# A change to a kernel

A Trainium2 kernel in Tile. Each change is traced through the code before it is run; then its result is given, and at the end why.

## The inputs

From the reference program:

~~~python
D_MODEL = 1024
BATCH = 1
SEQ = 256
DEPTH = 2
D_MIX = D_MODEL
D_RG = D_MIX // 2
RG_BLOCKS = 8
RG_BLOCK_W = D_RG // RG_BLOCKS
CONV_W = 4
RG_C = 8.0
GLA_HEADS = 4
GLA_VD = D_MIX - D_RG
GLA_KD = GLA_VD // 2
GLA_DK = GLA_KD // GLA_HEADS
GLA_DV = GLA_VD // GLA_HEADS
GLA_RANK = 16
GLA_TAU = 16.0
GLA_CHUNK = 64
D_IN = 2 * D_RG + 2 * GLA_KD + 2 * GLA_VD + GLA_RANK
D_FF = 2816
N_EXPERTS = 8
TOP_K = 2
N_DENSE = (DEPTH + 1) // 2
N_MOE = DEPTH // 2
EPS = 1e-6
kernel_name = "hybrid_rglru_gla_moe_adaln_trunk"
_drawn_inputs = setup_inputs
def setup_inputs(seed: int = 0) -> dict:
    key = jax.random.key(seed)
    ks = jax.random.split(key, 32)
    def nrm(k, shape, scale):
        return scale * jax.random.normal(k, shape, jnp.float32)
    a0 = jax.random.uniform(ks[13], (DEPTH, D_RG), jnp.float32, 0.9, 0.999)
    a_root = a0 ** (1.0 / RG_C)
    rg_lambda = jnp.log(a_root) - jnp.log1p(-a_root)
    return {
        "x": nrm(ks[0], (BATCH, SEQ, D_MODEL), 1.0),
        "c": nrm(ks[1], (BATCH, D_MODEL), 1.0),
        "ada_w": nrm(ks[2], (DEPTH, D_MODEL, 6 * D_MODEL), 0.5 * D_MODEL ** -0.5),
        "ada_b": nrm(ks[3], (DEPTH, 6 * D_MODEL), 0.01),
        "norm_mix_g": 1.0 + nrm(ks[4], (DEPTH, D_MODEL), 0.05),
        "norm_ffn_g": 1.0 + nrm(ks[5], (DEPTH, D_MODEL), 0.05),
        "w_in": nrm(ks[6], (DEPTH, D_MODEL, D_IN), D_MODEL ** -0.5),
        "rg_conv_w": nrm(ks[7], (DEPTH, CONV_W, D_RG), CONV_W ** -0.5),
        "rg_conv_b": nrm(ks[8], (DEPTH, D_RG), 0.01),
        "rg_wa": nrm(ks[9], (DEPTH, RG_BLOCKS, RG_BLOCK_W, RG_BLOCK_W), RG_BLOCK_W ** -0.5),
        "rg_ba": nrm(ks[10], (DEPTH, D_RG), 0.01),
        "rg_wx": nrm(ks[11], (DEPTH, RG_BLOCKS, RG_BLOCK_W, RG_BLOCK_W), RG_BLOCK_W ** -0.5),
        "rg_bx": nrm(ks[12], (DEPTH, D_RG), 0.01),
        "rg_lambda": rg_lambda,
        "gla_wg2": nrm(ks[14], (DEPTH, GLA_RANK, GLA_KD), GLA_RANK ** -0.5),
        "gla_bg": nrm(ks[15], (DEPTH, GLA_KD), 0.1),
        "gla_norm_g": 1.0 + nrm(ks[16], (DEPTH, GLA_DV), 0.05),
        "w_out": nrm(ks[17], (DEPTH, D_MIX, D_MODEL), D_MIX ** -0.5),
        "ffn_w1": nrm(ks[18], (N_DENSE, D_MODEL, D_FF), D_MODEL ** -0.5),
        "ffn_w3": nrm(ks[19], (N_DENSE, D_MODEL, D_FF), D_MODEL ** -0.5),
        "ffn_w2": nrm(ks[20], (N_DENSE, D_FF, D_MODEL), D_FF ** -0.5),
        "router_w": nrm(ks[21], (N_MOE, D_MODEL, N_EXPERTS), D_MODEL ** -0.5),
        "moe_w1": nrm(ks[22], (N_MOE, N_EXPERTS, D_MODEL, D_FF), D_MODEL ** -0.5),
        "moe_w3": nrm(ks[23], (N_MOE, N_EXPERTS, D_MODEL, D_FF), D_MODEL ** -0.5),
        "moe_w2": nrm(ks[24], (N_MOE, N_EXPERTS, D_FF, D_MODEL), D_FF ** -0.5),
        "final_g": 1.0 + nrm(ks[25], (D_MODEL,), 0.05),
    }
def setup_inputs(seed=0):
    import zlib
    import numpy as np
    out = dict(_drawn_inputs(seed))
    spreads = {}
    factors = {'rg_conv_b': 4.403, 'rg_ba': 64.0, 'rg_bx': 44.518, 'gla_bg': 3.915, 'gla_norm_g': 3.926}
    for name, (base, spread) in spreads.items():
        noise = np.random.default_rng([zlib.crc32(name.encode()), seed]).standard_normal(out[name].shape)
        drawn = base * np.exp(spread * noise) if base else spread * noise
        out[name] = __import__('jax').numpy.asarray(drawn.astype(out[name].dtype))
    for name, factor in factors.items():
        out[name] = (out[name] * factor).astype(out[name].dtype)
    return out
~~~

## The kernel

This version passes the check below. Parts that the changes do not touch are left out, as marked.

~~~python
from contextlib import ExitStack
import concourse.bass as bass
import concourse.tile as tile
from concourse import mybir
from concourse._compat import with_exitstack
from concourse.masks import make_identity
F32 = mybir.dt.float32
F32R = mybir.dt.float32r
I32 = mybir.dt.int32
AF = mybir.ActivationFunctionType
ALU = mybir.AluOpType
AX = mybir.AxisListType
PSUM = bass.MemoryType.PSUM
P = 128
SEQ, D, DEPTH = 256, 1024, 2
NT = SEQ // P
KD = D // P
DFF = 2816
KF = DFF // P
NE = 8
EPS = 1e-6
TAU = 16.0
RAW_BUFS = 6
SPLIT_BUFS = 5
_COLS = {}
def _plan_cols():
    off = 0
    for name, n in (
        ("nmg", 16), ("nfg", 16), ("cT", 8), ("convw", 32), ("convb", 8), ("ba", 8),
        ("bx", 8), ("lam", 8), ("bg", 4), ("glag", 2), ("rw", 64),
    ):
        _COLS[name] = (off, n)
        off += n
    return off
NCOLS = _plan_cols()
# ... lines 36 to 57 left out
):
    nc = tc.nc
    pe, dve, act, pool = nc.tensor, nc.vector, nc.scalar, nc.gpsimd
    cst = ctx.enter_context(tc.tile_pool(name="cst", bufs=1))
    wk = ctx.enter_context(tc.tile_pool(name="wk", bufs=2))
    rawp = ctx.enter_context(tc.tile_pool(name="rawp", bufs=RAW_BUFS))
    splp = ctx.enter_context(tc.tile_pool(name="splp", bufs=SPLIT_BUFS))
    psa = ctx.enter_context(tc.tile_pool(name="psa", bufs=4, space=PSUM))
    psb = ctx.enter_context(tc.tile_pool(name="psb", bufs=2, space=PSUM))
    psm = ctx.enter_context(tc.tile_pool(name="psm", bufs=2, space=PSUM))
    uid = [0]
    def nm(s):
        uid[0] += 1
        return f"{s}{uid[0]}"
    def pa():
        return psa.tile([P, 512], F32, tag="a", name=nm("pa"))
    def pb():
        return psb.tile([P, 512], F32, tag="b", name=nm("pb"))
    def pm():
        return psm.tile([P, 512], F32, tag="m", name=nm("pm"))
    def const(shape, dt, name):
        return cst.tile(shape, dt, tag=name, name=name)
    def load(ap):
        t = rawp.tile([P, 2048], F32, tag="raw", name=nm("raw"))
        nc.sync.dma_start(t[:], ap)
        return t
    def split(src, n=1024):
        hi = splp.tile([P, 1024], F32R, tag="whi", name=nm("whi"))
        lo = splp.tile([P, 1024], F32R, tag="wlo", name=nm("wlo"))
        act.activation(hi[:, :n], src, AF.Copy)
        dve.tensor_tensor(lo[:, :n], src, hi[:, :n].bitcast(F32), op=ALU.subtract)
        return hi, lo
    def mm3(ps, l_hi, l_lo, r_hi, r_lo, first, last):
        pe.matmul(ps, l_hi, r_hi, start=first, stop=False)
        pe.matmul(ps, l_hi, r_lo, start=False, stop=False)
        pe.matmul(ps, l_lo, r_hi, start=False, stop=last)
# ... lines 94 to 97 left out
    def col(name, i, n=1):
        o = _COLS[name][0] + i
        return cv[:, o:o + n]
    ident = const([P, P], F32, "ident")
# ... lines 102 to 108 left out
    cs = const([P, KD], F32, "cs")
    act.activation(cs[:], col("cT", 0, 8), AF.Silu)
    cact = const([P, KD, 32], F32, "cact")
    dve.tensor_copy(cact[:], cs[:].unsqueeze(2).to_broadcast([P, KD, 32]))
    lam = col("lam", 0, 8)
    spc = const([P, 8], F32, "spc")
    nspc = const([P, 8], F32, "nspc")
    e_ = const([P, 8], F32, "sp_e")
    s_ = const([P, 8], F32, "sp_s")
    q_ = const([P, 8], F32, "sp_q")
    act.activation(e_[:], lam, AF.Abs)
    act.activation(e_[:], e_[:], AF.Exp, scale=-1.0)
    dve.tensor_scalar(s_[:], e_[:], 2.0, None, op0=ALU.add)
    dve.reciprocal(s_[:], s_[:])
    dve.tensor_tensor(s_[:], s_[:], e_[:], op=ALU.mult)
    dve.tensor_tensor(q_[:], s_[:], s_[:], op=ALU.mult)
    dve.memset(e_[:], 1.0 / 19.0)
    for k in range(8, -1, -1):
        dve.tensor_tensor(e_[:], e_[:], q_[:], op=ALU.mult)
        dve.tensor_scalar(e_[:], e_[:], 1.0 / (2 * k + 1), None, op0=ALU.add)
    dve.tensor_tensor(e_[:], e_[:], s_[:], op=ALU.mult)
    dve.tensor_scalar(s_[:], lam, -1.0, 0.0, op0=ALU.mult, op1=ALU.max)
    dve.scalar_tensor_tensor(s_[:], e_[:], 2.0, s_[:], op0=ALU.mult, op1=ALU.add)
    dve.tensor_scalar(spc[:], s_[:], 8.0, None, op0=ALU.mult)
    dve.tensor_scalar(nspc[:], s_[:], -8.0, None, op0=ALU.mult)
    keep = const([P, SEQ], F32, "keep")
    pool.memset(keep[:], 1.0)
    pool.memset(keep[:].rearrange("p (c i) -> p c i", i=64)[:, :, 0:1], 0.0)
    cmf = const([P, P], F32, "cmf")
    pool.memset(cmf[:], 1.0)
    pool.affine_select(cmf[:], cmf[:], pattern=[[1, P]], compare_op=ALU.is_ge, fill=0.0,
                       base=0, channel_multiplier=-1)
    pool.memset(cmf[0:64, 64:128], 0.0)
    cmask = const([P, P], I32, "cmask")
    dve.tensor_copy(cmask[:], cmf[:])
    def transpose(o, i):
        pe.transpose(o, i, ident[:i.shape[0], :i.shape[0]])
    gate_m = const([P, D], F32, "gate_m")
    gate_f = const([P, D], F32, "gate_f")
    mod = {}
    def ada_group(layer, g):
        bias = wk.tile([P, 512], F32, tag="abias", name=nm("abias"))
        for j in range(4):
            o = g * 2048 + j * 512
            act.dma_start(bias[32 * j:32 * j + 32, :],
                          ada_b[layer:layer + 1, o:o + 512].to_broadcast([32, 512]))
        ps = pb()
        for k in range(KD):
            w = load(ada_w[layer, k * P:(k + 1) * P, g * 2048:(g + 1) * 2048])
            for j in range(4):
                pe.matmul(ps[32 * j:32 * j + 32, :], cact[:, k, :], w[:, j * 512:(j + 1) * 512],
                          start=(k == 0), stop=(k == KD - 1))
        row = wk.tile([P, 512], F32, tag="arow", name=nm("arow"))
        dve.tensor_tensor(row[:], ps[:], bias[:], op=ALU.add)
        kinds = (("sh_m", "sc_m"), ("gt_m", "sh_f"), ("sc_f", "gt_f"))[g]
        if any(kd[:2] != "gt" for kd in kinds):
            tp = pm()
            tv = tp[:].rearrange("p (b j) -> p b j", b=4)
            for b in range(4):
                transpose(tv[:, b, :], row[:, b * P:(b + 1) * P])
            for v, kd in enumerate(kinds):
                if kd[:2] == "gt":
                    continue
                m = cst.tile([P, KD], F32, tag=f"{kd}{layer}", name=f"{kd}{layer}")
                for jj in range(2):
                    c0 = 32 * (2 * v + jj)
                    dve.tensor_copy(m[:, 4 * jj:4 * jj + 4].unsqueeze(2), tv[:, :, c0:c0 + 1])
                if kd[:2] == "sc":
                    gn = col("nmg" if kd == "sc_m" else "nfg", 8 * layer, 8)
                    dve.scalar_tensor_tensor(m[:], m[:], 1.0, gn, op0=ALU.add, op1=ALU.mult)
                mod[kd, layer] = m
        for v, kd in enumerate(kinds):
            if kd[:2] != "gt":
                continue
            dst = gate_m if kd == "gt_m" else gate_f
            for jj in range(2):
                c0 = 32 * (2 * v + jj)
                bp = pm()
                pe.matmul(bp[:], ident[:, c0:c0 + 1].to_broadcast([P, P]), row[:], start=True, stop=True)
                act.activation(dst[:, jj * 512:(jj + 1) * 512], bp[:], AF.Copy)
    def rms(dst):
        ss = wk.tile([P, NT], F32, tag="ss", name=nm("ss"))
        for b in range(NT):
            act.activation(dst[:, b, :], xs[:, b, :], AF.Square, accum_out=ss[:, b:b + 1])
        dve.tensor_scalar(ss[:], ss[:], 1.0 / D, EPS, op0=ALU.mult, op1=ALU.add)
        rs = wk.tile([P, NT], F32, tag="rs", name=nm("rs"))
        pool.tensor_tensor(rs[:], ss[:], mhalf[:, :NT], op=ALU.pow)
        for b in range(NT):
            dve.tensor_scalar(dst[:, b, :], xs[:, b, :], rs[:, b:b + 1], None, op0=ALU.mult)
    def modulated(xn, a, b, use):
        for k in range(0, KD, 2):
            tp = pm()
            tv = tp[:].rearrange("p (k t) -> p k t", k=2)
            for kk in range(2):
                for t in range(NT):
                    transpose(tv[:, kk, t * P:(t + 1) * P], xn[:, t, (k + kk) * P:(k + kk + 1) * P])
            h = wk.tile([P, 2, SEQ], F32, tag="h32", name=nm("h32"))
            for kk in range(2):
                act.activation(h[:, kk, :], tv[:, kk, :], AF.Identity,
                               bias=b[:, k + kk:k + kk + 1], scale=a[:, k + kk:k + kk + 1])
            use(k, h)
    def hi_lo_into(hi, lo):
        def use(k, h):
            dve.tensor_copy(hi[:, k:k + 2, :], h[:])
            dve.tensor_tensor(lo[:, k:k + 2, :], h[:], hi[:, k:k + 2, :].bitcast(F32), op=ALU.subtract)
        return use
    def wide(tag):
        return cst.tile([P, KD, SEQ], F32R, tag=tag, name=nm(tag))
    def stationary_pair(ps, unit, h_hi, h_lo):
        parts = [split(unit[:, 0:1024]), split(unit[:, 1024:2048])]
        pv = ps.rearrange("p (b t) -> p b t", b=2)
        for b in range(2):
            for k in range(KD):
                hi, lo = parts[k // 4]
                o = (k % 4) * 256 + b * P
                wh, wl = hi[:, o:o + P], lo[:, o:o + P]
                pe.matmul(pv[:, b, :], wh, h_hi[:, k, :], start=(k == 0), stop=False)
                pe.matmul(pv[:, b, :], wh, h_lo[:, k, :], start=False, stop=False)
                pe.matmul(pv[:, b, :], wl, h_hi[:, k, :], start=False, stop=(k == KD - 1))
        return pv
    def residual(units, kt, l_hi, l_lo, gate):
        acc = [[pb(), pb()], [pa(), pa()]]
        n = 2 * len(units)
        for u, ap in enumerate(units):
            w = load(ap)
            for i in range(2):
                k = kt(2 * u + i)
                hi, lo = split(w[:, i * 1024:(i + 1) * 1024])
                for t in range(NT):
                    for c in range(2):
                        mm3(acc[t][c][:], l_hi[:, k, t * P:(t + 1) * P], l_lo[:, k, t * P:(t + 1) * P],
                            hi[:, c * 512:(c + 1) * 512], lo[:, c * 512:(c + 1) * 512],
                            2 * u + i == 0, 2 * u + i == n - 1)
        for t in range(NT):
            for c in range(2):
                s = slice(c * 512, (c + 1) * 512)
                y = wk.tile([P, 512], F32, tag="y", name=nm("y"))
                dve.tensor_tensor(y[:], acc[t][c][:], gate[:, s], op=ALU.mult)
                dve.tensor_tensor(xs[:, t, s], xs[:, t, s], y[:], op=ALU.add)
    def mixer(layer, before_out):
        xn = cst.tile([P, NT, D], F32, tag="xn", name=nm("xn"))
        rms(xn)
        h_hi, h_lo = wide("wide_hi"), wide("wide_lo")
        modulated(xn, mod["sc_m", layer], mod["sh_m", layer], hi_lo_into(h_hi, h_lo))
        with tc.tile_pool(name=f"mix{layer}", bufs=1) as mp:
            def mt(shape, name, dt=F32):
                return mp.tile(shape, dt, tag=name, name=f"{name}{layer}")
            bda, bdx = mt([P, 4, P], "bda"), mt([P, 4, P], "bdx")
            for bd, w in ((bda, wa), (bdx, wx)):
                pool.memset(bd[:], 0.0)
                for p in range(2):
                    act.dma_start(bd[64 * p:64 * p + 64, :, 64 * p:64 * p + 64],
                                  w[layer, p::2].rearrange("g d e -> d g e"))
            wg = mt([16, 256], "wg")
            act.dma_start(wg[:], wg2[layer])
            fw = mt([P, P], "fw")
            act.dma_start(fw[:], winf[layer])
            fhi, flo = mt([P, P], "fhi", F32R), mt([P, P], "flo", F32R)
            act.activation(fhi[:], fw[:], AF.Copy)
            dve.tensor_tensor(flo[:], fw[:], fhi[:].bitcast(F32), op=ALU.subtract)
            ps = pa()
# ... lines 270 to 279 left out
            for b in range(2):
                bgc = col("bg", 2 * layer + b)
                act.activation(ya[:, b, :], pv[:, b, :], AF.Abs, bias=bgc)
                dve.tensor_scalar(lf[:, b, :], pv[:, b, :], bgc, 0.0, op0=ALU.add, op1=ALU.min)
            act.activation(ya[:], ya[:], AF.Exp, scale=-1.0)
            act.activation(ya[:], ya[:], AF.Ln, bias=one[:])
            dve.tensor_tensor(lf[:], lf[:], ya[:], op=ALU.subtract)
            for b in range(2):
                dve.tensor_tensor_scan(cum[:, b, :], keep[:], lf[:, b, :], 0.0, op0=ALU.mult, op1=ALU.add)
            def chunks(t):
                return t[:].rearrange("p b (c i) -> p (b c) i", i=64)
            e1, e2, e3, e4 = (mt([P, 2, SEQ], f"e{i}") for i in range(4))
            cc = chunks(cum)
            dve.tensor_tensor(chunks(ya), cc, cc[:, :, 31:32].to_broadcast([P, 8, 64]), op=ALU.subtract)
            dve.tensor_tensor(chunks(lf), cc, cc[:, :, 63:64].to_broadcast([P, 8, 64]), op=ALU.subtract)
            act.activation(e1[:], ya[:], AF.Exp, scale=1.0 / TAU)
            act.activation(e2[:], ya[:], AF.Exp, scale=-1.0 / TAU)
            act.activation(e3[:], lf[:], AF.Exp, scale=-1.0 / TAU)
            act.activation(e4[:], cum[:], AF.Exp, scale=1.0 / TAU)
            dec = mt([P, 8], "dec")
            dve.tensor_copy(dec[:].unsqueeze(2), chunks(e4)[:, :, 63:64])
            ps = pa()
            pv = stationary_pair(ps[:], load(win[layer, 0]), h_hi, h_lo)
            dve.tensor_tensor(e2[:], e2[:], pv, op=ALU.mult)
            dve.tensor_tensor(e3[:], e3[:], pv, op=ALU.mult)
            kloc, kend = e2, e3
            ps = pa()
            pv = stationary_pair(ps[:], load(win[layer, 1]), h_hi, h_lo)
            dve.scalar_tensor_tensor(e1[:], e1[:], 0.125, pv, op0=ALU.mult, op1=ALU.mult)
            dve.scalar_tensor_tensor(e4[:], e4[:], 0.125, pv, op0=ALU.mult, op1=ALU.mult)
            qloc, qint = e1, e4
            tp = pm()
            tv = tp[:].rearrange("p (t b c) -> p t b c", t=2, b=2)
            for t in range(NT):
                for b in range(2):
                    transpose(tv[:, t, b, :], kend[:, b, t * P:(t + 1) * P])
            kn = mt([P, 2, 2, P], "ya")
            act.activation(kn[:], tv, AF.Copy)
            st = mt([P, 2, 4, P], "st")
            pool.memset(st[:], 0.0)
            sc = [pm(), pm()]
            for b in range(2):
                for t in range(NT):
                    for h in range(2):
                        r = slice(64 * h, 64 * h + 64)
                        pe.matmul(sc[h][:].rearrange("p (n i) -> p n i", n=4)[:, 2 * b + t, :],
                                  kloc[r, b, t * P:(t + 1) * P], qloc[r, b, t * P:(t + 1) * P],
                                  start=True, stop=True)
            for h in range(2):
                dve.copy_predicated(st[:, h], cmask[:].unsqueeze(1).to_broadcast([P, 4, P]),
                                    sc[h][:].rearrange("p (n i) -> p n i", n=4))
            xp = mt([P, 4, SEQ + 4], "xp")
            pool.memset(xp[:, :, 0:3], 0.0)
            u = mt([P, 4, SEQ], "u")
            for i in range(2):
                ps = pa()
                pv = stationary_pair(ps[:], load(win[layer, 2 + i]), h_hi, h_lo)
                act.activation(xp[:, 2 * i:2 * i + 2, 3:3 + SEQ], pv, AF.Copy)
                for g in (2 * i, 2 * i + 1):
                    cw = lambda tap: col("convw", 16 * layer + 4 * tap + g)
                    dve.tensor_scalar(u[:, g, :], xp[:, g, 0:SEQ], cw(0), col("convb", 4 * layer + g),
                                      op0=ALU.mult, op1=ALU.add)
                    for tap in range(1, 4):
                        dve.scalar_tensor_tensor(u[:, g, :], xp[:, g, tap:tap + SEQ], cw(tap), u[:, g, :],
                                                 op0=ALU.mult, op1=ALU.add)
            r_, i_ = mt([P, 4, SEQ], "r_"), mt([P, 4, SEQ], "i_")
            for dst, bd, bn in ((r_, bda, "ba"), (i_, bdx, "bx")):
                for i in range(2):
                    ps = pa()
                    pv = ps[:].rearrange("p (b t) -> p b t", b=2)
                    for b in range(2):
                        g = 2 * i + b
                        pe.matmul(pv[:, b, :], bd[:, g, :], u[:, g, :], start=True, stop=True)
                    for b in range(2):
                        g = 2 * i + b
                        act.activation(dst[:, g, :], pv[:, b, :], AF.Sigmoid, bias=col(bn, 4 * layer + g))
            th = mt([P, 4, SEQ + 4], "xp")[:, :, :SEQ]
            for g in range(4):
                act.activation(th[:, g, :], r_[:, g, :], AF.Tanh, scale=spc[:, 4 * layer + g:4 * layer + g + 1])
            for g in range(4):
                act.activation(r_[:, g, :], r_[:, g, :], AF.Exp, scale=nspc[:, 4 * layer + g:4 * layer + g + 1])
            dve.tensor_tensor(u[:], u[:], i_[:], op=ALU.mult)
            act.activation(i_[:], r_[:], AF.Square)
            dve.scalar_tensor_tensor(th, i_[:], 1.0, th, op0=ALU.add, op1=ALU.mult)
            act.activation(th, th, AF.Sqrt)
            dve.memset(th[:, :, 0:1], 1.0)
            dve.tensor_tensor(u[:], u[:], th, op=ALU.mult)
            for g in range(4):
                dve.tensor_tensor_scan(i_[:, g, :], r_[:, g, :], u[:, g, :], 0.0, op0=ALU.mult, op1=ALU.add)
            def natural(u0, dst, func):
                ps = [pa(), pa()]
                for i in range(2):
                    w = load(win[layer, u0 + i])
                    for j in range(2):
                        hi, lo = split(w[:, j * 1024:(j + 1) * 1024])
                        for kk in range(2):
                            k = 4 * i + 2 * j + kk
                            s = slice(kk * 512, (kk + 1) * 512)
                            for t in range(NT):
                                ts_ = slice(t * P, (t + 1) * P)
                                mm3(ps[t][:], h_hi[:, k, ts_], h_lo[:, k, ts_], hi[:, s], lo[:, s],
                                    k == 0, k == KD - 1)
                for t in range(NT):
                    act.activation(dst[:, t, :], ps[t][:], func)
            vg = cst.tile([P, NT, D], F32, tag="xn", name=nm("vg"))
            v, gl = vg[:, :, 0:512], vg[:, :, 512:1024]
            natural(4, v, AF.Copy)
            ups = [pm(), pm()]
            uv = [t_[:].rearrange("p (c b e) -> p c b e", c=2, b=2) for t_ in ups]
            for c in range(3):
                t, r = c // 2, slice(64 * (c % 2), 64 * (c % 2) + 64)
                for b in range(2):
                    for h in range(2):
                        pe.matmul(uv[c % 2][64 * h:64 * h + 64, c // 2, b, :],
                                  kn[r, t, b, 64 * h:64 * h + 64],
                                  v[r, t, (2 * b + h) * P:(2 * b + h + 1) * P], start=True, stop=True)
            sta = mt([P, 4, 2, P], "sta")
            pool.memset(sta[:, 0], 0.0)
            dve.tensor_copy(sta[:, 1], uv[0][:, 0])
            for c in range(1, 3):
                for b in range(2):
                    dve.scalar_tensor_tensor(sta[:, c + 1, b, :], sta[:, c, b, :], dec[:, 4 * b + c:4 * b + c + 1],
                                             uv[c % 2][:, c // 2, b, :], op0=ALU.mult, op1=ALU.add)
            gg = mt([P, 4, SEQ], "gg")
            for i in range(2):
                ps = pa()
                pv = stationary_pair(ps[:], load(win[layer, 6 + i]), h_hi, h_lo)
                act.activation(gg[:, 2 * i:2 * i + 2, :], pv, AF.Gelu_apprx_tanh)
            ops = [pm(), pm()]
            ov = [o[:].rearrange("p (t b e) -> p t b e", t=2, b=2) for o in ops]
            for h in range(2):
                r = slice(64 * h, 64 * h + 64)
                for t in range(NT):
                    for b in range(2):
                        for c in (2 * t, 2 * t + 1):
                            pe.matmul(ov[h][64 * (c % 2):64 * (c % 2) + 64, t, b, :],
                                      qint[r, b, c * 64:(c + 1) * 64], sta[r, c, b, :],
                                      start=True, stop=False)
                        pe.matmul(ov[h][:, t, b, :], st[:, h, 2 * b + t, :],
                                  v[:, t, (2 * b + h) * P:(2 * b + h + 1) * P], start=False, stop=True)
            on = mt([P, NT, 4, P], "on")
            onp = on[:].rearrange("p t (b h) e -> p h t b e", h=2)
# ... lines 422 to 430 left out
            for h in range(2):
                for t in range(NT):
                    dve.tensor_tensor(onp[:, h, t], ov[h][:, t],
                                      rsv[:, h, t].unsqueeze(2).to_broadcast([P, 2, P]), op=ALU.mult)
            natural(8, gl, AF.Silu)
            onf = on[:].rearrange("p t h e -> p t (h e)")
            dve.tensor_tensor(onf, onf, gl, op=ALU.mult)
            m_hi, m_lo = wide("wide_hi"), wide("wide_lo")
            dve.tensor_tensor(gg[:], gg[:], i_[:], op=ALU.mult)
            act.activation(m_hi[:, 0:4, :], gg[:], AF.Copy)
            dve.tensor_tensor(m_lo[:, 0:4, :], gg[:], m_hi[:, 0:4, :].bitcast(F32), op=ALU.subtract)
            gcol = col("glag", layer)
            for b in range(2):
                tp = pm()
                tv = tp[:].rearrange("p (h t) -> p h t", h=2)
                for h in range(2):
                    for t in range(NT):
                        transpose(tv[:, h, t * P:(t + 1) * P], on[:, t, 2 * b + h, :])
                o = slice(4 + 2 * b, 6 + 2 * b)
                act.activation(m_hi[:, o, :], tv, AF.Copy, scale=gcol)
                dve.scalar_tensor_tensor(m_lo[:, o, :], tv, gcol, m_hi[:, o, :].bitcast(F32),
                                         op0=ALU.mult, op1=ALU.subtract)
            before_out()
            residual([wout[layer, i] for i in range(4)], lambda k: k, m_hi, m_lo, gate_m)
    def dense(layer):
        xn = cst.tile([P, NT, D], F32, tag="xn", name=nm("xn"))
        rms(xn)
        h_hi, h_lo = wide("wide_hi"), wide("wide_lo")
        modulated(xn, mod["sc_f", layer], mod["sh_f", layer], hi_lo_into(h_hi, h_lo))
        with tc.tile_pool(name="ffn", bufs=1) as fp:
            a_hi = fp.tile([P, KF, SEQ], F32R, tag="a_hi", name="a_hi")
            a_lo = fp.tile([P, KF, SEQ], F32R, tag="a_lo", name="a_lo")
            for u in range(11):
                p1, p3 = pa(), pa()
                stationary_pair(p1[:], load(f1[u]), h_hi, h_lo)
                s = wk.tile([P, 512], F32, tag="s", name=nm("s"))
                act.activation(s[:], p1[:], AF.Silu)
                stationary_pair(p3[:], load(f3[u]), h_hi, h_lo)
                dve.tensor_tensor(s[:], s[:], p3[:], op=ALU.mult)
                o = slice(2 * u, 2 * u + 2)
                sv = s[:].rearrange("p (b t) -> p b t", b=2)
                act.activation(a_hi[:, o, :], sv, AF.Copy)
                dve.tensor_tensor(a_lo[:, o, :], sv, a_hi[:, o, :].bitcast(F32), op=ALU.subtract)
            residual([f2[i] for i in range(11)], lambda k: k, a_hi, a_lo, gate_f)
    def experts(layer):
        A, B = mod["sc_f", layer], mod["sh_f", layer]
        xn = cst.tile([P, NT, D], F32, tag="xn", name=nm("xn"))
        rms(xn)
        ep = ctx.enter_context(tc.tile_pool(name="moe", bufs=1))
        def et(shape, name, dt=F32, bufs=1):
            return ep.tile(shape, dt, tag=name, name=nm(name), bufs=bufs)
        lg = pa()
        def route(k, h):
            for kk in range(2):
                pe.matmul(lg[:NE, :SEQ], col("rw", 8 * (k + kk), 8), h[:, kk, :],
                          start=(k + kk == 0), stop=(k + kk == KD - 1))
        modulated(xn, A, B, route)
        lgs = et([NE, SEQ], "lgs")
        act.activation(lgs[:], lg[:NE, :SEQ], AF.Copy)
        tp = pm()
        tv = tp[:, :NT * NE].rearrange("p (t e) -> p t e", t=NT)
        for t in range(NT):
# ... lines 493 to 500 left out
        for t in range(NT):
# ... lines 502 to 505 left out
            dve.tensor_tensor(eq_[:, t], eq_[:, t], tri8[:], op=ALU.mult)
        dve.tensor_tensor(gt_[:], gt_[:], eq_[:], op=ALU.add)
        rank = et([P, NT, NE], "rank")
        dve.tensor_reduce(rank[:], gt_[:], axis=AX.X, op=ALU.add)
        sel = et([P, NT, NE], "sel")
        dve.tensor_scalar(sel[:], rank[:], 2.0, None, op0=ALU.is_lt)
        mx = et([P, NT], "mx")
        dve.tensor_reduce(mx[:], l[:], axis=AX.X, op=ALU.max)
        gates = et([P, NT, NE], "gates")
        dve.tensor_tensor(gates[:], l[:], mx[:].unsqueeze(2).to_broadcast([P, NT, NE]), op=ALU.subtract)
        act.activation(gates[:], gates[:], AF.Exp)
        dve.tensor_tensor(gates[:], gates[:], sel[:], op=ALU.mult)
        den = et([P, NT], "den")
        dve.tensor_reduce(den[:], gates[:], axis=AX.X, op=ALU.add)
        dve.reciprocal(den[:], den[:])
        dve.tensor_tensor(gates[:], gates[:], den[:].unsqueeze(2).to_broadcast([P, NT, NE]), op=ALU.mult)
        tri = et([P, P], "tri")
        pool.memset(tri[:], 1.0)
        pool.affine_select(tri[:], tri[:], pattern=[[1, P]], compare_op=ALU.is_gt, fill=0.0,
                           base=0, channel_multiplier=-1)
        ones = et([P, P], "ones")
        pool.memset(ones[:], 1.0)
        pp = pm()
        pv = pp[:, :NT * NE].rearrange("p (t e) -> p t e", t=NT)
        pe.matmul(pv[:, 0, :], tri[:], sel[:, 0, :], start=True, stop=True)
        pe.matmul(pv[:, 1, :], ones[:], sel[:, 0, :], start=True, stop=False)
        pe.matmul(pv[:, 1, :], tri[:], sel[:, 1, :], start=False, stop=True)
        pos = et([P, NT, NE], "pos")
        dve.scalar_tensor_tensor(pos[:], pv, 1.0, sel[:], op0=ALU.add, op1=ALU.mult)
        cnt_ps = pm()
        for t in range(NT):
            pe.matmul(cnt_ps[:, :NE], ones[:], sel[:, t, :], start=(t == 0), stop=(t == NT - 1))
        cnt = et([P, 1], "cnt")
        dve.tensor_reduce(cnt[:], cnt_ps[:, :NE], axis=AX.X, op=ALU.max)
        dve.tensor_scalar(cnt[:], cnt[:], float(P), None, op0=ALU.is_gt)
        over = et([P, 1], "over", I32)
        dve.tensor_copy(over[:], cnt[:])
        iota_i = et([P, P], "iota_i", I32)
        pool.iota(iota_i[:], pattern=[[1, P]], base=1, channel_multiplier=0)
        iota = et([P, P], "iota")
        dve.tensor_copy(iota[:], iota_i[:])
        y = et([P, NT, D], "y")
        def one_hot(e, base):
            sh = pos
            if base:
                sh = et([P, NT, NE], "pos2")
                dve.tensor_scalar(sh[:], pos[:], -float(base), None, op0=ALU.add)
            oh = et([P, NT, P], "oh", bufs=2)
            for t in range(NT):
                dve.tensor_scalar(oh[:, t, :], iota[:], sh[:, t, e:e + 1], None, op0=ALU.is_equal)
            return oh
        xe = {}
        def prepare(e):
            oh = one_hot(e, 0)
            side = "wide_hi" if e % 2 == 0 else "wide_lo"
            both = cst.tile([P, KD, SEQ], F32R, tag=side, name=nm("xe"))
            x_hi, x_lo = both[:, :, 0:P], both[:, :, P:2 * P]
            for q in range(2):
                gp = pm()
                gv = gp[:].rearrange("p (k s) -> p k s", k=4)
                for kk in range(4):
                    k = 4 * q + kk
                    for t in range(NT):
                        pe.matmul(gv[:, kk, :], xn[:, t, k * P:(k + 1) * P], oh[:, t, :],
                                  start=(t == 0), stop=(t == NT - 1))
                h = wk.tile([P, 4, P], F32, tag="h32", name=nm("xe32"))
                for kk in range(4):
                    k = 4 * q + kk
                    act.activation(h[:, kk, :], gv[:, kk, :], AF.Identity, bias=B[:, k:k + 1], scale=A[:, k:k + 1])
                s = slice(4 * q, 4 * q + 4)
                dve.tensor_copy(x_hi[:, s, :], h[:])
                dve.tensor_tensor(x_lo[:, s, :], h[:], x_hi[:, s, :].bitcast(F32), op=ALU.subtract)
            tp = pm()
            tv = tp[:, :SEQ].rearrange("p (t s) -> p t s", t=NT)
            for t in range(NT):
                transpose(tv[:, t, :], oh[:, t, :])
            oht = et([P, NT, P], "oht", F32R, bufs=2)
            act.activation(oht[:], tv, AF.Copy)
            xe[e] = (x_hi, x_lo, oht)
        a_hi = et([P, KF, P], "a_hi", F32R)
        a_lo = et([P, KF, P], "a_lo", F32R)
        def turn(c, a):
            n = 4 if c < 5 else 2
            tp = pm()
            tv = tp[:].rearrange("p (b s) -> p b s", b=4)
            for b in range(n):
                transpose(tv[:, b, :], a[:, b * P:(b + 1) * P])
            o = slice(4 * c, 4 * c + n)
            act.activation(a_hi[:, o, :], tv[:, :n, :], AF.Copy)
            dve.tensor_tensor(a_lo[:, o, :], tv[:, :n, :], a_hi[:, o, :].bitcast(F32), op=ALU.subtract)
        def inner(e, c):
# ... lines 597 to 619 left out
            a = wk.tile([P, 512], F32, tag="s", name=nm("s"))
# ... lines 621 to 623 left out
        def outer(e):
            acc = [pb(), pb()]
            for u in range(11):
                w = load(m2[e, u])
                for i in range(2):
                    k = 2 * u + i
                    hi, lo = split(w[:, i * 1024:(i + 1) * 1024])
                    for c in range(2):
                        s = slice(c * 512, (c + 1) * 512)
                        mm3(acc[c][:], a_hi[:, k, :], a_lo[:, k, :], hi[:, s], lo[:, s], k == 0, k == KF - 1)
            return acc
        def scatter(e, acc):
            oht = xe[e][2]
            for c in range(2):
                o_hi = et([P, 512], "o_hi", F32R, bufs=2)
                o_lo = et([P, 512], "o_lo", F32R, bufs=2)
                act.activation(o_hi[:], acc[c][:], AF.Copy)
                dve.tensor_tensor(o_lo[:], acc[c][:], o_hi[:].bitcast(F32), op=ALU.subtract)
                s = slice(c * 512, (c + 1) * 512)
                for t in range(NT):
                    sp = pm()
                    pe.matmul(sp[:], oht[:, t, :], o_hi[:], start=True, stop=False)
                    pe.matmul(sp[:], oht[:, t, :], o_lo[:], start=False, stop=True)
                    gcol = gates[:, t, e:e + 1]
                    if e == 0:
                        dve.tensor_scalar(y[:, t, s], sp[:], gcol, None, op0=ALU.mult)
                    else:
                        dve.scalar_tensor_tensor(y[:, t, s], sp[:], gcol, y[:, t, s], op0=ALU.mult, op1=ALU.add)
        prepare(0)
        done = None
        for e in range(NE):
            last = None
            for c in range(6):
                a = inner(e, c)
                if c == 0 and done is not None:
                    scatter(*done)
                if last is not None:
                    turn(c - 1, last)
                last = a
# ... lines 663 to 668 left out
        with tc.If(flag > 0):
            for e in range(NE):
                oh = one_hot(e, P)
                h = cst.tile([P, KD, SEQ], F32, tag="wide_hi", name=nm("xo"))[:, :, 0:P]
# ... lines 673 to 691 left out
                for c in range(6):
# ... lines 693 to 702 left out
                    a = wk.tile([P, 512], F32, tag="s", name=nm("s"))
# ... lines 704 to 719 left out
                for c in range(2):
                    o = wk.tile([P, 512], F32, tag="y", name=nm("oo"))
                    act.activation(o[:], acc[c][:], AF.Copy)
                    s = slice(c * 512, (c + 1) * 512)
                    for t in range(NT):
                        sp = pm()
                        pe.matmul(sp[:], oht[:, t, :], o[:], start=True, stop=True)
                        dve.scalar_tensor_tensor(y[:, t, s], sp[:], gates[:, t, e:e + 1], y[:, t, s],
                                                 op0=ALU.mult, op1=ALU.add)
        fgt = et([P, D], "fgt")
        act.dma_start(fgt[:], fg.to_broadcast([P, D]))
        for t in range(NT):
            dve.tensor_tensor(y[:, t, :], y[:, t, :], gate_f[:], op=ALU.mult)
            dve.tensor_tensor(xs[:, t, :], xs[:, t, :], y[:, t, :], op=ALU.add)
        rms(y)
        for t in range(NT):
            dve.tensor_tensor(y[:, t, :], y[:, t, :], fgt[:], op=ALU.mult)
            nc.sync.dma_start(out[t * P:(t + 1) * P, :], y[:, t, :])
    ada_group(0, 0)
    def rest0():
        ada_group(0, 1)
        ada_group(0, 2)
    def rest1():
        ada_group(1, 1)
        ada_group(1, 2)
    mixer(0, rest0)
    ada_group(1, 0)
    dense(0)
    mixer(1, rest1)
    experts(1)
def _layouts(np, a):
    f = np.ascontiguousarray
    def cols8(v):
        v = v.reshape(-1, P)
        return v.T
    def k_units(w, cols):
        w = w.reshape(KD, P, -1, 256)
        return w.transpose(2, 1, 0, 3).reshape(-1, P, 2048)
    def half_units(w):
        w = w.reshape(2, 4, P, -1, 512)
        return w.transpose(3, 0, 2, 1, 4).reshape(-1, P, 2048)
    def row_units(w):
        return w.reshape(-1, 2, P, 1024).transpose(0, 2, 1, 3).reshape(-1, P, 2048)
    cols = np.concatenate([
        cols8(a["norm_mix_g"]), cols8(a["norm_ffn_g"]), cols8(a["c"]), cols8(a["rg_conv_w"]),
        cols8(a["rg_conv_b"]), cols8(a["rg_ba"]), cols8(a["rg_bx"]), cols8(a["rg_lambda"]),
        cols8(a["gla_bg"]), cols8(a["gla_norm_g"]),
        a["router_w"][0].reshape(KD, P, NE).transpose(1, 0, 2).reshape(P, KD * NE),
    ], axis=1)
    def win_units(w):
        return np.concatenate([
            k_units(w[:, 1280:1536], 256),
            k_units(w[:, 1024:1280], 256),
            k_units(w[:, 0:512], 512),
            half_units(w[:, 1536:2048]),
            k_units(w[:, 512:1024], 512),
            half_units(w[:, 2048:2560]),
        ])
    def moe_units(w):
        return np.concatenate([half_units(w[:, :2560]), k_units(w[:, 2560:], 256)])
    return {
        "x": f(a["x"].reshape(SEQ, D)),
        "cols": f(cols),
        "ada_w": f(a["ada_w"]),
        "ada_b": f(a["ada_b"]),
        "win": np.stack([win_units(w) for w in a["w_in"]]),
        "winf": f(a["w_in"][:, :, 2560:].reshape(DEPTH, KD, P, 16).transpose(0, 2, 1, 3).reshape(DEPTH, P, P)),
        "wa": f(a["rg_wa"]),
        "wx": f(a["rg_wx"]),
        "wg2": f(a["gla_wg2"]),
        "wout": np.stack([row_units(w) for w in a["w_out"]]),
        "f1": f(k_units(a["ffn_w1"][0], DFF)),
        "f3": f(k_units(a["ffn_w3"][0], DFF)),
        "f2": f(row_units(a["ffn_w2"][0])),
        "m1": np.stack([moe_units(w) for w in a["moe_w1"][0]]),
        "m3": np.stack([moe_units(w) for w in a["moe_w3"][0]]),
        "m2": np.stack([row_units(w) for w in a["moe_w2"][0]]),
        "fg": f(a["final_g"].reshape(1, D)),
    }
def kernel(**inputs):
# ... lines 800 to 807 left out
    for name, a in laid.items():
        arrays[f"in_{name}_dram"] = a
        args.append(nc.dram_tensor(f"in_{name}_dram", a.shape, _mybir.dt.from_np(a.dtype), kind="ExternalInput").ap())
    args.append(nc.dram_tensor("out_0_dram", (SEQ, D), F32, kind="ExternalOutput").ap())
# ... lines 812 to 816 left out
~~~

## The check

Each version is built for the chip and then run in the instruction-level simulator with its race detector on. The run must end, and the outputs must be finite and agree with the reference within bounds. A version can fail by a data race, a semaphore race, a deadlock, NaN or inf, wrong values, a read of memory that it has not written, or a refusal by the build. The simulator fills memory that was never written with NaN and refuses most reads of bytes that still belong to an earlier tile. Tile gives a tile its slot at its first write; tiles of one tag take their slots in the order in which the code first writes them, while other ready work may be reordered; a deadlock over slots is found when the kernel is built.

## Change 1, to the kernel above

~~~diff
--- before.py
+++ after.py
@@ -131,6 +131,8 @@
     dve.scalar_tensor_tensor(s_[:], e_[:], 2.0, s_[:], op0=ALU.mult, op1=ALU.add)
     dve.tensor_scalar(spc[:], s_[:], 8.0, None, op0=ALU.mult)
     dve.tensor_scalar(nspc[:], s_[:], -8.0, None, op0=ALU.mult)
+    ones = const([P, P], F32, "ones")
+    pool.memset(ones[:], 1.0)
     keep = const([P, SEQ], F32, "keep")
     pool.memset(keep[:], 1.0)
     pool.memset(keep[:].rearrange("p (c i) -> p c i", i=64)[:, :, 0:1], 0.0)
@@ -146,18 +148,34 @@
     gate_m = const([P, D], F32, "gate_m")
     gate_f = const([P, D], F32, "gate_f")
     mod = {}
-    def ada_group(layer, g):
+    def ada_group(layer, g, on_dve=False):
         bias = wk.tile([P, 512], F32, tag="abias", name=nm("abias"))
         for j in range(4):
             o = g * 2048 + j * 512
             act.dma_start(bias[32 * j:32 * j + 32, :],
                           ada_b[layer:layer + 1, o:o + 512].to_broadcast([32, 512]))
-        ps = pb()
+        if on_dve:
+            acc = cst.tile([P, 2048], F32, tag="xn", name=nm("aacc"))
+        else:
+            ps = pb()
         for k in range(KD):
             w = load(ada_w[layer, k * P:(k + 1) * P, g * 2048:(g + 1) * 2048])
+            if on_dve:
+                if k == 0:
+                    dve.tensor_scalar(acc[:], w[:], cs[:, 0:1], None, op0=ALU.mult)
+                else:
+                    dve.scalar_tensor_tensor(acc[:], w[:], cs[:, k:k + 1], acc[:], op0=ALU.mult, op1=ALU.add)
+            else:
+                for j in range(4):
+                    pe.matmul(ps[32 * j:32 * j + 32, :], cact[:, k, :], w[:, j * 512:(j + 1) * 512],
+                              start=(k == 0), stop=(k == KD - 1))
+            if k < KD - 1:
+                yield
+        if on_dve:
+            ps = pb()
             for j in range(4):
-                pe.matmul(ps[32 * j:32 * j + 32, :], cact[:, k, :], w[:, j * 512:(j + 1) * 512],
-                          start=(k == 0), stop=(k == KD - 1))
+                pe.matmul(ps[32 * j:32 * j + 32, :], ones[:, 0:32], acc[:, j * 512:(j + 1) * 512],
+                          start=True, stop=True)
         row = wk.tile([P, 512], F32, tag="arow", name=nm("arow"))
         dve.tensor_tensor(row[:], ps[:], bias[:], op=ALU.add)
         kinds = (("sh_m", "sc_m"), ("gt_m", "sh_f"), ("sc_f", "gt_f"))[g]
@@ -178,14 +196,26 @@
                     dve.scalar_tensor_tensor(m[:], m[:], 1.0, gn, op0=ALU.add, op1=ALU.mult)
                 mod[kd, layer] = m
         for v, kd in enumerate(kinds):
-            if kd[:2] != "gt":
-                continue
-            dst = gate_m if kd == "gt_m" else gate_f
-            for jj in range(2):
-                c0 = 32 * (2 * v + jj)
-                bp = pm()
-                pe.matmul(bp[:], ident[:, c0:c0 + 1].to_broadcast([P, P]), row[:], start=True, stop=True)
-                act.activation(dst[:, jj * 512:(jj + 1) * 512], bp[:], AF.Copy)
+            if kd[:2] == "gt":
+                rows[kd, layer] = (row, 64 * v)
+        yield
+    rows = {}
+    def gate(kind, layer, dst):
+        row, c0 = rows[kind, layer]
+        for jj in range(2):
+            bp = pm()
+            pe.matmul(bp[:], ident[:, c0 + 32 * jj:c0 + 32 * jj + 1].to_broadcast([P, P]), row[:],
+                      start=True, stop=True)
+            act.activation(dst[:, jj * 512:(jj + 1) * 512], bp[:], AF.Copy)
+    queue = []
+    def fill(n):
+        while n > 0 and queue:
+            if next(queue[0], "end") == "end":
+                queue.pop(0)
+            else:
+                n -= 1
+    def rest():
+        fill(1000)
     def rms(dst):
         ss = wk.tile([P, NT], F32, tag="ss", name=nm("ss"))
         for b in range(NT):
@@ -214,6 +244,10 @@
         return use
     def wide(tag):
         return cst.tile([P, KD, SEQ], F32R, tag=tag, name=nm(tag))
+    def load_fill(ap, n):
+        t = load(ap)
+        fill(n)
+        return t
     def stationary_pair(ps, unit, h_hi, h_lo):
         parts = [split(unit[:, 0:1024]), split(unit[:, 1024:2048])]
         pv = ps.rearrange("p (b t) -> p b t", b=2)
@@ -245,7 +279,7 @@
                 y = wk.tile([P, 512], F32, tag="y", name=nm("y"))
                 dve.tensor_tensor(y[:], acc[t][c][:], gate[:, s], op=ALU.mult)
                 dve.tensor_tensor(xs[:, t, s], xs[:, t, s], y[:], op=ALU.add)
-    def mixer(layer, before_out):
+    def mixer(layer, per_unit):
         xn = cst.tile([P, NT, D], F32, tag="xn", name=nm("xn"))
         rms(xn)
         h_hi, h_lo = wide("wide_hi"), wide("wide_lo")
@@ -299,12 +333,12 @@
             dec = mt([P, 8], "dec")
             dve.tensor_copy(dec[:].unsqueeze(2), chunks(e4)[:, :, 63:64])
             ps = pa()
-            pv = stationary_pair(ps[:], load(win[layer, 0]), h_hi, h_lo)
+            pv = stationary_pair(ps[:], load_fill(win[layer, 0], per_unit), h_hi, h_lo)
             dve.tensor_tensor(e2[:], e2[:], pv, op=ALU.mult)
             dve.tensor_tensor(e3[:], e3[:], pv, op=ALU.mult)
             kloc, kend = e2, e3
             ps = pa()
-            pv = stationary_pair(ps[:], load(win[layer, 1]), h_hi, h_lo)
+            pv = stationary_pair(ps[:], load_fill(win[layer, 1], per_unit), h_hi, h_lo)
             dve.scalar_tensor_tensor(e1[:], e1[:], 0.125, pv, op0=ALU.mult, op1=ALU.mult)
             dve.scalar_tensor_tensor(e4[:], e4[:], 0.125, pv, op0=ALU.mult, op1=ALU.mult)
             qloc, qint = e1, e4
@@ -333,7 +367,7 @@
             u = mt([P, 4, SEQ], "u")
             for i in range(2):
                 ps = pa()
-                pv = stationary_pair(ps[:], load(win[layer, 2 + i]), h_hi, h_lo)
+                pv = stationary_pair(ps[:], load_fill(win[layer, 2 + i], per_unit), h_hi, h_lo)
                 act.activation(xp[:, 2 * i:2 * i + 2, 3:3 + SEQ], pv, AF.Copy)
                 for g in (2 * i, 2 * i + 1):
                     cw = lambda tap: col("convw", 16 * layer + 4 * tap + g)
@@ -369,7 +403,7 @@
             def natural(u0, dst, func):
                 ps = [pa(), pa()]
                 for i in range(2):
-                    w = load(win[layer, u0 + i])
+                    w = load_fill(win[layer, u0 + i], per_unit)
                     for j in range(2):
                         hi, lo = split(w[:, j * 1024:(j + 1) * 1024])
                         for kk in range(2):
@@ -403,7 +437,7 @@
             gg = mt([P, 4, SEQ], "gg")
             for i in range(2):
                 ps = pa()
-                pv = stationary_pair(ps[:], load(win[layer, 6 + i]), h_hi, h_lo)
+                pv = stationary_pair(ps[:], load_fill(win[layer, 6 + i], per_unit), h_hi, h_lo)
                 act.activation(gg[:, 2 * i:2 * i + 2, :], pv, AF.Gelu_apprx_tanh)
             ops = [pm(), pm()]
             ov = [o[:].rearrange("p (t b e) -> p t b e", t=2, b=2) for o in ops]
@@ -450,27 +484,30 @@
                 act.activation(m_hi[:, o, :], tv, AF.Copy, scale=gcol)
                 dve.scalar_tensor_tensor(m_lo[:, o, :], tv, gcol, m_hi[:, o, :].bitcast(F32),
                                          op0=ALU.mult, op1=ALU.subtract)
-            before_out()
+            rest()
+            gate("gt_m", layer, gate_m)
             residual([wout[layer, i] for i in range(4)], lambda k: k, m_hi, m_lo, gate_m)
-    def dense(layer):
+    def dense(layer, per_unit):
         xn = cst.tile([P, NT, D], F32, tag="xn", name=nm("xn"))
         rms(xn)
         h_hi, h_lo = wide("wide_hi"), wide("wide_lo")
         modulated(xn, mod["sc_f", layer], mod["sh_f", layer], hi_lo_into(h_hi, h_lo))
+        gate("gt_f", layer, gate_f)
         with tc.tile_pool(name="ffn", bufs=1) as fp:
             a_hi = fp.tile([P, KF, SEQ], F32R, tag="a_hi", name="a_hi")
             a_lo = fp.tile([P, KF, SEQ], F32R, tag="a_lo", name="a_lo")
             for u in range(11):
                 p1, p3 = pa(), pa()
-                stationary_pair(p1[:], load(f1[u]), h_hi, h_lo)
+                stationary_pair(p1[:], load_fill(f1[u], per_unit), h_hi, h_lo)
                 s = wk.tile([P, 512], F32, tag="s", name=nm("s"))
                 act.activation(s[:], p1[:], AF.Silu)
-                stationary_pair(p3[:], load(f3[u]), h_hi, h_lo)
+                stationary_pair(p3[:], load_fill(f3[u], per_unit), h_hi, h_lo)
                 dve.tensor_tensor(s[:], s[:], p3[:], op=ALU.mult)
                 o = slice(2 * u, 2 * u + 2)
                 sv = s[:].rearrange("p (b t) -> p b t", b=2)
                 act.activation(a_hi[:, o, :], sv, AF.Copy)
                 dve.tensor_tensor(a_lo[:, o, :], sv, a_hi[:, o, :].bitcast(F32), op=ALU.subtract)
+            rest()
             residual([f2[i] for i in range(11)], lambda k: k, a_hi, a_lo, gate_f)
     def experts(layer):
         A, B = mod["sc_f", layer], mod["sh_f", layer]
@@ -523,8 +560,6 @@
         pool.memset(tri[:], 1.0)
         pool.affine_select(tri[:], tri[:], pattern=[[1, P]], compare_op=ALU.is_gt, fill=0.0,
                            base=0, channel_multiplier=-1)
-        ones = et([P, P], "ones")
-        pool.memset(ones[:], 1.0)
         pp = pm()
         pv = pp[:, :NT * NE].rearrange("p (t e) -> p t e", t=NT)
         pe.matmul(pv[:, 0, :], tri[:], sel[:, 0, :], start=True, stop=True)
@@ -650,6 +685,7 @@
                     else:
                         dve.scalar_tensor_tensor(y[:, t, s], sp[:], gcol, y[:, t, s], op0=ALU.mult, op1=ALU.add)
         prepare(0)
+        gate("gt_f", layer, gate_f)
         done = None
         for e in range(NE):
             last = None
@@ -735,17 +771,13 @@
         for t in range(NT):
             dve.tensor_tensor(y[:, t, :], y[:, t, :], fgt[:], op=ALU.mult)
             nc.sync.dma_start(out[t * P:(t + 1) * P, :], y[:, t, :])
-    ada_group(0, 0)
-    def rest0():
-        ada_group(0, 1)
-        ada_group(0, 2)
-    def rest1():
-        ada_group(1, 1)
-        ada_group(1, 2)
-    mixer(0, rest0)
-    ada_group(1, 0)
-    dense(0)
-    mixer(1, rest1)
+    for _ in ada_group(0, 0):
+        pass
+    queue += [ada_group(0, 1), ada_group(0, 2)]
+    mixer(0, 2)
+    queue += [ada_group(1, g, True) for g in range(3)]
+    dense(0, 1)
+    mixer(1, 0)
     experts(1)
 def _layouts(np, a):
     f = np.ascontiguousarray
~~~

### Trace

1. The diff, hunk by hunk.
- A new constant `ones` [P,P] F32 in `cst`, set by `pool.memset`.
- `ada_group` becomes a generator. With `on_dve` it sums on VectorE into `acc` (`cst`, tag "xn"), then runs four matmuls into a late `pb()`.
- The gate broadcast leaves `ada_group`. `rows[kd, layer]` keeps `row` (`wk`, tag "arow", 2 slots), and `gate()` reads it later through `pm()`. New `queue`, `fill` and `rest`.
- `load_fill` places ada work behind a weight load (tag "raw", 6 slots). `mixer` and `dense` gain `per_unit`.
- `gate` calls appear in `mixer`, `dense` and `experts`; the local `ones` of `experts` goes.
- The driver fills the queue: layer 0 groups 1 and 2, then three layer 1 groups on VectorE.

2. Generator counts. Each group yields for k = 0..6 and once at the end: 8 yields. `next(queue[0], "end")` gives None at a yield, so only exhaustion pops. Mixer 0 calls `load_fill` for units 0, 1, 2, 3, two in `natural(4)`, 6, 7, two in `natural(8)`: 10 calls of 2, room for 20 against 16. Group (0,1) ends at call 4 and (0,2) at call 8. Dense makes 22 calls of 1 against 24 yields, and `rest()` runs the last two: k = 6, then k = 7 with the tail. `mixer(1, 0)` runs `fill(0)` on work already finished.

3. Are modulation columns ready? `mod["sc_m", 0]` and `mod["sh_m", 0]` come from (0,0), drained first. `mod["sh_f", 0]` and `mod["sc_f", 0]` come from (0,1) and (0,2), before `dense(0, 1)`. All of layer 1 is done by the `rest()` ahead of dense's `residual`. No key is looked up before it is written.

4. Is a kept `row` overwritten before its gate reads it? Two "arow" slots rotate: (0,0) slot 0, (0,1) slot 1, (0,2) slot 0, (1,0) slot 1, (1,1) slot 0, (1,2) slot 1. (1,0) needs the release of (0,1), whose last reader is `gate("gt_m", 0, gate_m)` in mixer 0, written before dense. (1,1) needs (0,2), read by `gate("gt_f", layer, gate_f)` before dense's loop. (1,1) and (1,2) stay to the gates in mixer 1 and experts, and no later "arow" exists. The reads precede the next owners in code order, so neither overwrite nor slot cycle arises.

5. Gate offsets. The old column was 32·(2v+jj); now it is 64v + 32jj. `gt_m` has v = 0: 0, 32. `gt_f` has v = 1: 64, 96. Equal. Each gate writes all 1024 columns before its reader: `gate_m` before mixer's `residual`, `gate_f` before dense's `residual` and before the final multiply in `experts`. Layer 1 rewrites follow layer 0 reads, and the dependency tracker sees that pair on the same tile.

6. Does `acc` in tag "xn" (one slot) trample dense's `xn`? Dense's `xn` is last read by the transposes of `modulated`, before the first `load_fill`. The first write of `acc`, `dve.tensor_scalar(acc[:], w[:], cs[:, 0:1], ...)`, comes after. Next owner: group (1,1) at k = 0, after the four matmuls of (1,0), and so on; then mixer 1's `xn`, after `rest()`. Bytes agree: 2048·4 = 8192 = 2·1024·4. Each owner's accessors all stand ahead of the next owner's first write, with no backward wait.

7. Arithmetic. `acc[p, n]` = Σk cs[p,k]·w[128k+p, n]. `ones[:, 0:32]` as a 128x32 stationary operand sums over p and repeats the row on 32 partitions, as `cact` did. `cs` is a constant never rewritten. The first term initialises `acc`, the other seven add in place, and both VectorE tensor inputs start at partition 0.

8. PSUM. In mixer 0 a `pb()` bank stays open across unrelated matmuls. Does another start flag clear it? The Trainium skill's PSUM page says the first matmul clears the written bits of its whole bank on the quadrants it writes. Interleaved work targets `pa` and `pm`, other banks, and j = 0..3 each own one quadrant. Nothing else takes a `pb` before `residual`. The late VectorE form has one start per quadrant, so no partial sum is lost.

9. `pm` has two slots; is a fill ever written with both held by unread tiles? `sc` is drained by `copy_predicated` before unit 2. `ups` is drained by the `sta` loop before unit 6, where (0,2) ends. `ops` is allocated after unit 7 and read by the `onp` multiplies before `natural(8)`. In dense, no `pm` is live inside the loop. In `experts` the transposes of `prepare(0)` are copied to `oht` before the gate. Every holder is released by earlier code.

10. "raw" slots. At most w plus two ada loads stand between a load and its split: three of six. The ada tiles are consumed by PE or VectorE at once, independent of w. This does not deadlock. "abias" has two slots and groups run one after another.

11. `ones` has 128 partitions, is written before any reader, and serves the expert counting with the same shape and values. `gate` in `residual` is a parameter that hides the function only there. Left-out lines of `experts` cannot be checked for a local of that name.

12. Space, since the mixer grows by 512 bytes. raw 6·8192 = 49152; split 10·4096 = 40960; `wk` about 20608; `cst` with `ones` about 46272 (`xs` taken as 8192). Printed mix tiles, with `ya`, `lf`, `cum` at 2048 each: about 53856. Total 210848, against about 212,800: about 2,000 bytes remain for unseen mixer tiles (lines 270 to 279 and 422 to 430). A [16,256] low-rank tile would take 1024 and still fit. The skill's SBUF page gives about 208 KiB as usable. The dense pool is smaller at 45056, and `experts` only moves the 512 bytes. The margin is thin and its end is not visible.

13. Weighing. No printed line gives an unordered access, unwritten read or slot cycle. The riskiest new access is `acc` in tag "xn", closed by `modulated` reading dense's `xn` before the first `load_fill`. Next is the kept `row`, closed by gates preceding the next owner. The residual doubt is space in the mixer. The forecast is a pass.

Verdict before the run: it passes the check (chance of passing: 85 in 100).

### Result

The version passed the check.

## Why change 1 passed

A near version deadlocked:

~~~text
DeadlockException: Deadlock detected!
Tile pb356_2848 (needed by I-2860, InstMatmult from kernel.py::91) is waiting for a slot of tag 'b' of pool 'psb' (bufs=2); all of that tag's slots are held by pb350_2825, pb355_2847.
Tile arow351_2830 (needed by I-2831, InstTensorTensor from kernel.py::180) is waiting for a slot of tag 'arow' of pool 'wk' (bufs=2); all of that tag's slots are held by arow104_934, arow295_2357.
Tile whi372_2937 (needed by I-2939, InstActivation from kernel.py::87) is waiting for a slot of tag 'whi' of pool 'splp' (bufs=5); all of that tag's slots are held by whi360_2853, whi362_2869, whi365_2887, whi367_2903, whi370_2921.
[cut]
~~~

From that version to this one:

~~~diff
--- before.py
+++ after.py
@@ -493,4 +493,5 @@
         h_hi, h_lo = wide("wide_hi"), wide("wide_lo")
         modulated(xn, mod["sc_f", layer], mod["sh_f", layer], hi_lo_into(h_hi, h_lo))
+        gate("gt_f", layer, gate_f)
         with tc.tile_pool(name="ffn", bufs=1) as fp:
             a_hi = fp.tile([P, KF, SEQ], F32R, tag="a_hi", name="a_hi")
@@ -508,5 +509,4 @@
                 dve.tensor_tensor(a_lo[:, o, :], sv, a_hi[:, o, :].bitcast(F32), op=ALU.subtract)
             rest()
-            gate("gt_f", layer, gate_f)
             residual([f2[i] for i in range(11)], lambda k: k, a_hi, a_lo, gate_f)
     def experts(layer):
~~~

The place most easily broken is the `arow` tag, with two slots. A gate row now stays in its slot until `gate` reads it, and three further groups each want a slot during dense. What keeps it right is `gate("gt_f", layer, gate_f)` placed before dense's loop: the last read of the (0,2) row then precedes every layer 1 row in code.

In the near version that call stood after `rest()`. Counting `nm` names back from `pb350`, `arow351` is the row of (1,2), `arow295` that of (1,1), still wanted by mixer 1's gate, and `arow104`, from layer 0, that of (0,2). Both slots are held. The row of (1,2) needs the gate that releases `arow104`, but that gate's matmul comes after it: its `pm` tiles follow the `tp` that transposes `arow351`, and one tag's tiles are first written in code order. This link is likely; the message, which is cut, does not name it. The waits on `pb356` and `whi372` follow: `pb350` is the bank that `arow351` was to read, and the residual stands behind it.

The deciding rule, that slots go by first write in code order and a cycle is found at build, comes from the statement of the check and the message. A chip run was not run.

The trace in hindsight. Step 4 decided it: the gates read kept rows before the next owners. Two steps are partly false. Step 4 says "(1,1) needs (0,2)" and gives (1,2) "slot 1"; the message shows (1,1)'s `arow295` placed while (0,2)'s `arow104` was still held, so a freed slot is taken, not a fixed rotation. The tile that needs (0,2) released is (1,2). Step 9 says "before unit 6, where (0,2) ends"; with two yields per call it ends at the eighth call, unit 7, still before `ops` is allocated. Step 12 rested on left-out lines and an assumed size for `xs`, and step 11 left names in `experts` open; the pass settles that the space fits and the names resolve.

To carry over. When a tile is kept for a later read while a generator goes on allocating its tag, list the live holders at each new first write and check that enough of their last reads stand earlier in the code, including reads that share another tag's write order.
